# The TensorE loop that projects and transposes the value tiles, written out trip by trip, with two long calls re-wrapped

A Trainium2 kernel in raw Bass, reviewed for correctness before it was run.

## The reference

~~~python
import math
import jax, jax.numpy as jnp
from jax import lax
import numpy as np
D_MODEL = 2048
BATCH = 1
SEQ = 256
DEPTH = 1
DEC_BATCH = 8
DEC_SEQ = 8
PAST_LEN = 2048
PAGE_SIZE = 128
N_HEADS_ATTN = 8
HEAD_DIM_QK = 64
HEAD_DIM_V = 2 * HEAD_DIM_QK
ATTN_WIDTH = N_HEADS_ATTN * HEAD_DIM_V
CONV_WIDTH = D_MODEL - ATTN_WIDTH
CONV_GROUPS = 8
CONV_KERNEL = 31
D_FF = 5632
D_PLE = 256
Q_BLOCK = 128
RMS_EPS = 1e-6
LN_EPS = 1e-5
NEG_INF = -1e30
QK_COLS = N_HEADS_ATTN * 2 * HEAD_DIM_QK
IN_COLS = 2 * QK_COLS + ATTN_WIDTH + 2 * CONV_WIDTH
POOL_NUM, POOL_DEN = 5, 4
kernel_name = "hymba_diffattn_conformer_step"
def rms_norm(x, g):
    xf = x.astype(jnp.float32)
    y = xf * lax.rsqrt(jnp.mean(xf * xf, axis=-1, keepdims=True) + RMS_EPS)
    return (y * g).astype(x.dtype)
def group_layer_norm(x, g, b):
    xf = x.astype(jnp.float32).reshape(*x.shape[:-1], CONV_GROUPS, -1)
    mu = jnp.mean(xf, axis=-1, keepdims=True)
    var = jnp.mean(jnp.square(xf - mu), axis=-1, keepdims=True)
    y = ((xf - mu) * lax.rsqrt(var + LN_EPS)).reshape(x.shape)
    return (y * g + b).astype(x.dtype)
def swiglu(x, w_gate, w_up, w_down):
    return (jax.nn.silu(x @ w_gate) * (x @ w_up)) @ w_down
def alibi_slopes():
    return jnp.asarray(np.array([2.0 ** (-8.0 * (h + 1) / N_HEADS_ATTN) for h in range(N_HEADS_ATTN)], dtype=np.float32))
def alibi_bias(qpos, kpos):
    dist = (qpos[:, None] - kpos[None, :]).astype(jnp.float32)
    return jnp.where(dist[None] >= 0, -alibi_slopes()[:, None, None] * dist[None], NEG_INF)
def lambda_init(layer_idx):
    return 0.8 - 0.6 * math.exp(-0.3 * layer_idx)
def diff_weights(s, lam):
    p = jax.nn.softmax(s, axis=-1)
    return p[:, :, 0] - lam * p[:, :, 1]
def diff_attn_prompt(q, k, v, lam):
    b, s = q.shape[:2]
    nblk = s // Q_BLOCK
    scale = HEAD_DIM_QK ** -0.5
    kpos = jnp.arange(s)
    qb = q.reshape(b, nblk, Q_BLOCK, *q.shape[2:]).swapaxes(0, 1)
    def one_block(args):
        q_blk, i = args
        qpos = i * Q_BLOCK + jnp.arange(Q_BLOCK)
        sc = jnp.einsum('bqhmd,bkhmd->bhmqk', q_blk, k, preferred_element_type=jnp.float32) * scale
        w = diff_weights(sc + alibi_bias(qpos, kpos)[None, :, None], lam)
        return jnp.einsum('bhqk,bkhd->bqhd', w.astype(v.dtype), v, preferred_element_type=jnp.float32).astype(v.dtype)
    out = lax.map(one_block, (qb, jnp.arange(nblk)))
    return out.swapaxes(0, 1).reshape(b, s, N_HEADS_ATTN, HEAD_DIM_V)
def diff_attn_sample(q, k_new, v_new, k_past, v_past, lam):
    t = q.shape[1]
    p = k_past.shape[1]
    scale = HEAD_DIM_QK ** -0.5
    s_past = jnp.einsum('bqhmd,bkhmd->bhmqk', q, k_past, preferred_element_type=jnp.float32)
    s_new = jnp.einsum('bqhmd,bkhmd->bhmqk', q, k_new, preferred_element_type=jnp.float32)
    sc = jnp.concatenate([s_past, s_new], axis=-1) * scale
    qpos = p + jnp.arange(t)
    kpos = jnp.arange(p + t)
    w = diff_weights(sc + alibi_bias(qpos, kpos)[None, :, None], lam).astype(v_new.dtype)
    out = (jnp.einsum('bhqk,bkhd->bqhd', w[..., :p], v_past, preferred_element_type=jnp.float32)
           + jnp.einsum('bhqk,bkhd->bqhd', w[..., p:], v_new, preferred_element_type=jnp.float32))
    return out.astype(v_new.dtype)
def conformer_conv(c_in, conv_prev, w_dw, b_dw, g_cn, b_cn):
    a, g = jnp.split(c_in, 2, axis=-1)
    u = a * jax.nn.sigmoid(g)
    u_ext = jnp.concatenate([conv_prev.astype(u.dtype), u], axis=1)
    y = lax.conv_general_dilated(u_ext, w_dw[:, None, :].astype(u.dtype), window_strides=(1,), padding='VALID',
                                 dimension_numbers=('NWC', 'WIO', 'NWC'), feature_group_count=CONV_WIDTH) + b_dw
    y = jax.nn.silu(group_layer_norm(y, g_cn, b_cn))
    return y, u_ext[:, -(CONV_KERNEL - 1):]
def layer_forward(h, p_l, conv_prev, attend, layer_idx, W):
    b, s, _ = h.shape
    h = h + 0.5 * swiglu(rms_norm(h, W['g_ffn1']), W['w_ffn1_gate'], W['w_ffn1_up'], W['w_ffn1_down'])
    u = rms_norm(h, W['g_mix']) @ W['w_in']
    q = u[..., :QK_COLS].reshape(b, s, N_HEADS_ATTN, 2, HEAD_DIM_QK)
    k = u[..., QK_COLS:2 * QK_COLS].reshape(b, s, N_HEADS_ATTN, 2, HEAD_DIM_QK)
    v = u[..., 2 * QK_COLS:2 * QK_COLS + ATTN_WIDTH].reshape(b, s, N_HEADS_ATTN, HEAD_DIM_V)
    c_in = u[..., 2 * QK_COLS + ATTN_WIDTH:]
    lam_init = lambda_init(layer_idx)
    lam = (jnp.exp(jnp.sum(W['lambda_q1'].astype(jnp.float32) * W['lambda_k1'].astype(jnp.float32)))
           - jnp.exp(jnp.sum(W['lambda_q2'].astype(jnp.float32) * W['lambda_k2'].astype(jnp.float32))) + lam_init)
    o_attn = attend(q, k, v, lam)
    o_attn = (rms_norm(o_attn, W['g_subln']) * (1.0 - lam_init)).reshape(b, s, ATTN_WIDTH)
    o_conv, conv_new = conformer_conv(c_in, conv_prev, W['w_dw'], W['b_dw'], W['g_conv_norm'], W['b_conv_norm'])
    h = h + jnp.concatenate([o_attn, o_conv.astype(o_attn.dtype)], axis=-1) @ W['w_out']
    h = h + 0.5 * swiglu(rms_norm(h, W['g_ffn2']), W['w_ffn2_gate'], W['w_ffn2_up'], W['w_ffn2_down'])
    gate = jax.nn.sigmoid(rms_norm(h, W['g_ple']) @ W['w_ple_gate'])
    h = h + (p_l @ W['w_ple_proj']) * gate
    k_rows = k.reshape(b, s, N_HEADS_ATTN, 2 * HEAD_DIM_QK)
    return h, k_rows, v, conv_new
def setup_inputs(seed: int = 0) -> dict:
    key = jax.random.key(seed)
    ks = iter(jax.random.split(key, 40))
    f32 = jnp.float32
    n_pages = PAST_LEN // PAGE_SIZE
    n_pool = (DEC_BATCH * n_pages * POOL_NUM) // POOL_DEN
    def nrm(shape, scale=1.0):
        return jax.random.normal(next(ks), shape, f32) * scale
    def gain(shape):
        return 1.0 + nrm(shape, 0.05)
    page_table = jax.random.permutation(next(ks), n_pool)[:DEC_BATCH * n_pages].reshape(DEC_BATCH, n_pages).astype(jnp.int32)
    return {
        'x_prompt': nrm((BATCH, SEQ, D_MODEL)),
        'x_sample': nrm((DEC_BATCH, DEC_SEQ, D_MODEL)),
        'cache_k': nrm((DEPTH, n_pool, PAGE_SIZE, N_HEADS_ATTN, 2 * HEAD_DIM_QK)),
        'cache_v': nrm((DEPTH, n_pool, PAGE_SIZE, N_HEADS_ATTN, HEAD_DIM_V)),
        'state_conv': nrm((DEPTH, DEC_BATCH, CONV_KERNEL - 1, CONV_WIDTH)),
        'page_table': page_table,
        'p_prompt': nrm((DEPTH, BATCH, SEQ, D_PLE)),
        'p_sample': nrm((DEPTH, DEC_BATCH, DEC_SEQ, D_PLE)),
        'g_ffn1': gain((DEPTH, D_MODEL)),
        'w_ffn1_gate': nrm((DEPTH, D_MODEL, D_FF), D_MODEL ** -0.5),
        'w_ffn1_up': nrm((DEPTH, D_MODEL, D_FF), D_MODEL ** -0.5),
        'w_ffn1_down': nrm((DEPTH, D_FF, D_MODEL), D_FF ** -0.5),
        'g_mix': gain((DEPTH, D_MODEL)),
        'w_in': nrm((DEPTH, D_MODEL, IN_COLS), D_MODEL ** -0.5),
        'lambda_q1': nrm((DEPTH, HEAD_DIM_QK), 0.1),
        'lambda_k1': nrm((DEPTH, HEAD_DIM_QK), 0.1),
        'lambda_q2': nrm((DEPTH, HEAD_DIM_QK), 0.1),
        'lambda_k2': nrm((DEPTH, HEAD_DIM_QK), 0.1),
        'g_subln': gain((DEPTH, HEAD_DIM_V)),
        'w_dw': nrm((DEPTH, CONV_KERNEL, CONV_WIDTH), CONV_KERNEL ** -0.5),
        'b_dw': nrm((DEPTH, CONV_WIDTH), 0.01),
        'g_conv_norm': gain((DEPTH, CONV_WIDTH)),
        'b_conv_norm': nrm((DEPTH, CONV_WIDTH), 0.01),
        'w_out': nrm((DEPTH, D_MODEL, D_MODEL), D_MODEL ** -0.5),
        'g_ffn2': gain((DEPTH, D_MODEL)),
        'w_ffn2_gate': nrm((DEPTH, D_MODEL, D_FF), D_MODEL ** -0.5),
        'w_ffn2_up': nrm((DEPTH, D_MODEL, D_FF), D_MODEL ** -0.5),
        'w_ffn2_down': nrm((DEPTH, D_FF, D_MODEL), D_FF ** -0.5),
        'g_ple': gain((DEPTH, D_MODEL)),
        'w_ple_gate': nrm((DEPTH, D_MODEL, D_MODEL), D_MODEL ** -0.5),
        'w_ple_proj': nrm((DEPTH, D_PLE, D_MODEL), D_PLE ** -0.5),
        'g_final': gain((D_MODEL,)),
    }
def reference(x_prompt, x_sample, cache_k, cache_v, state_conv, page_table, p_prompt, p_sample,
              g_ffn1, w_ffn1_gate, w_ffn1_up, w_ffn1_down, g_mix, w_in,
              lambda_q1, lambda_k1, lambda_q2, lambda_k2, g_subln,
              w_dw, b_dw, g_conv_norm, b_conv_norm, w_out,
              g_ffn2, w_ffn2_gate, w_ffn2_up, w_ffn2_down,
              g_ple, w_ple_gate, w_ple_proj, g_final):
    n_pages = page_table.shape[1]
    past = n_pages * PAGE_SIZE
    h_p = x_prompt
    h_s = x_sample
    kp_l, vp_l, cp_l, ks_l, vs_l, cs_l = [], [], [], [], [], []
    for l in range(DEPTH):
        W = dict(g_ffn1=g_ffn1[l], w_ffn1_gate=w_ffn1_gate[l], w_ffn1_up=w_ffn1_up[l], w_ffn1_down=w_ffn1_down[l],
                 g_mix=g_mix[l], w_in=w_in[l],
                 lambda_q1=lambda_q1[l], lambda_k1=lambda_k1[l], lambda_q2=lambda_q2[l], lambda_k2=lambda_k2[l],
                 g_subln=g_subln[l], w_dw=w_dw[l], b_dw=b_dw[l], g_conv_norm=g_conv_norm[l], b_conv_norm=b_conv_norm[l],
                 w_out=w_out[l], g_ffn2=g_ffn2[l], w_ffn2_gate=w_ffn2_gate[l], w_ffn2_up=w_ffn2_up[l],
                 w_ffn2_down=w_ffn2_down[l], g_ple=g_ple[l], w_ple_gate=w_ple_gate[l], w_ple_proj=w_ple_proj[l])
        zero_conv = jnp.zeros((h_p.shape[0], CONV_KERNEL - 1, CONV_WIDTH), h_p.dtype)
        h_p, kp, vp, cp = layer_forward(h_p, p_prompt[l], zero_conv, diff_attn_prompt, l, W)
        k_past = cache_k[l][page_table].reshape(page_table.shape[0], past, N_HEADS_ATTN, 2, HEAD_DIM_QK)
        v_past = cache_v[l][page_table].reshape(page_table.shape[0], past, N_HEADS_ATTN, HEAD_DIM_V)
        attend_s = lambda q, k, v, lam, kpst=k_past, vpst=v_past: diff_attn_sample(q, k, v, kpst, vpst, lam)
        h_s, ksn, vsn, csn = layer_forward(h_s, p_sample[l], state_conv[l], attend_s, l, W)
        kp_l.append(kp); vp_l.append(vp); cp_l.append(cp)
        ks_l.append(ksn); vs_l.append(vsn); cs_l.append(csn)
    y_prompt = rms_norm(h_p, g_final)
    y_sample = rms_norm(h_s, g_final)
    k_prompt = jnp.stack(kp_l)
    v_prompt = jnp.stack(vp_l)
    conv_prompt = jnp.stack(cp_l)
    k_sample = jnp.stack(ks_l)
    v_sample = jnp.stack(vs_l)
    conv_sample = jnp.stack(cs_l)
    return (y_prompt, y_sample, k_prompt, v_prompt, conv_prompt, k_sample, v_sample, conv_sample)
_drawn_inputs = setup_inputs
def setup_inputs(seed=0):
    import zlib
    import numpy as np
    out = dict(_drawn_inputs(seed))
    spreads = {}
    factors = {'lambda_q1': 8.0,
     'g_subln': 2.792,
     'b_dw': 8.0,
     'g_conv_norm': 2.822,
     'b_conv_norm': 8.0,
     'g_ffn2': 3.656,
     'g_ple': 7.245}
    for name, (base, spread) in spreads.items():
        noise = np.random.default_rng([zlib.crc32(name.encode()), seed]).standard_normal(out[name].shape)
        drawn = base * np.exp(spread * noise) if base else spread * noise
        out[name] = __import__('jax').numpy.asarray(drawn.astype(out[name].dtype))
    for name, factor in factors.items():
        out[name] = (out[name] * factor).astype(out[name].dtype)
    return out
~~~

## The kernel before

This version passed the check below.

Parts that the change does not touch are left out, as marked.

~~~python
from contextlib import ExitStack
import numpy as np
import concourse.bass as bass
from concourse import mybir
F32 = mybir.dt.float32
F32R = mybir.dt.float32r
I32 = mybir.dt.int32
ALU = mybir.AluOpType
ACT = mybir.ActivationFunctionType
AX = mybir.AxisListType
P = 128
D = 2048
SEQ = 256
NB = 8
TS = 8
NTOK = SEQ + NB * TS
KD = D // P
DFF = 5632
FPC = 4
CHUNKS = DFF // P // FPC
HEADS = 8
QD = 64
PAGE = 128
PAST = 2048
PAGES = PAST // PAGE
NPOOL = 160
TAPS = 31
HIST = TAPS - 1
TAP_STEPS = TAPS + 1
PLE_K = 2
RMS_EPS = 1e-6
LN_EPS = 1e-5
LAM_INIT = 0.2
MASKED = -1e32
SLAB = 16
RAW = 4
FFN_SLABS = 12
N_FFN = CHUNKS * FFN_SLABS
N_IN = 40
S_FFN1 = 0
S_IN = S_FFN1 + N_FFN
S_OUT = S_IN + N_IN
S_FFN2 = S_OUT + KD
S_PLE = S_FFN2 + N_FFN
N_PLE = 2 + KD
SLABS_ALL = S_PLE + N_PLE
POOL_TILES = 4
KV_SLOTS = PAGES // 2
KCOLS = PAST + NB * TS
EV0 = 4
G_FFN1, G_MIX, G_FFN2, G_PLE, G_FINAL = (KD * i for i in range(5))
G_CN = KD * 5
B_CN = G_CN + 8
G_SUB = B_CN + 8
N_VEC = G_SUB + 1
def hymba_step(nc, x_t, slabs_ffn1, slabs_in, slabs_out, slabs_ffn2, slabs_ple, k_pool, v_pool, pages,
               state_ext, p_t, vecs, dw, lams, y_t, k_t, v_tok, conv_p, conv_s):
    ctx = ExitStack()
    with ctx:
# ... lines 60 to 62 left out
        ctx.enter_context(nc.sbuf_tensor("arena", [P, arena_bytes // 4], F32))
# ... lines 64 to 87 left out
        v_at = at[0]
        vtok = place("vtok", [P, 3, HEADS * P])
        u_p = place("u_p", [P, 8, HIST + SEQ])
        u_s = place("u_s", [P, 8, NB, HIST + TS])
# ... lines 92 to 121 left out
        S = place("S", [P, 2, KCOLS], offset=x_at)
        ET = place("ET", [P, 2, PAGES + 1, P], offset=x_at + 2 * KCOLS * 4)
# ... lines 124 to 158 left out
        p_at = v_at + 4 * KD * NTOK
        p_raw = place("p_raw", [P, PLE_K, NTOK], offset=p_at)
        p_hi = place("p_hi", [P, PLE_K, NTOK], F32R, offset=p_at + 4 * PLE_K * NTOK)
        p_lo = place("p_lo", [P, PLE_K, NTOK], F32R, offset=p_at + 8 * PLE_K * NTOK)
        bank = [ctx.enter_context(nc.psum_tensor(f"bank{i}", [P, 512], F32)) for i in range(8)]
        NORM = bank[7]
        K_BANK, T_BANK, O_BANK = bank[0:2], bank[2:4], bank[4:6]
        G_BANK, H_BANK = bank[6], bank[7]
        def sem(name):
            return ctx.enter_context(nc.semaphore(name))
# ... lines 169 to 206 left out
        v_turned = sem("v_turned")
        vtok_done = sem("vtok_done")
        v_used = sem("v_used")
        qb_ready = sem("qb_ready")
# ... lines 211 to 252 left out
        p_hi_done = sem("p_hi_done")
        p_done = sem("p_done")
        y_done = sem("y_done")
        y_pool = sem("y_pool")
        hg_done = sem("hg_done")
        N_SMALL = 2
# ... lines 259 to 261 left out
        X_OF = {0: X_FFN1, 1: X_IN, 2: X_FFN2, 3: X_PLE}
        GAINS = {0: G_FFN1, 1: G_MIX, 2: G_FFN2, 3: G_PLE}
        X_BUF = {0: (x_hi, x_lo), 1: (x_hi, x_lo), 2: (x2_hi, x2_lo), 3: (x_hi, x_lo)}
        OUT_ORDER = [11, 12, 13, 14, 15, 8, 9, 10] + list(range(HEADS))
        S_PARTS = ((SEQ, NTOK - TS), (NTOK - TS, NTOK))
        block = ctx.enter_context(nc.Block())
        @block.sync
        def _(sp):
# ... lines 270 to 279 left out
            for j in range(1, RAW):
                slab(slabs_ffn1, j, j, j, None)
            with sp.Fori(1, N_FFN // RAW) as i:
                for j in range(RAW):
                    slab(slabs_ffn1, 4 * i + j, S_FFN1 + 4 * i + j, j, "split")
            with sp.Fori(0, N_IN // RAW) as i:
                for j in range(RAW):
                    slab(slabs_in, 4 * i + j, S_IN + 4 * i + j, j, "split")
# ... lines 288 to 315 left out
            load_values(0, lambda g: keys_used(1, g))
            with sp.Fori(2, NB) as b:
                load_keys(b, lambda g: values_used(b - 2, g))
                load_values(b - 1, lambda g: keys_used(b, g))
            load_values(NB - 1, lambda g: values_used(NB - 2, g))
            for j in range(RAW):
                values_used(NB - 1, j + RAW)
                slab(slabs_out, j, S_OUT + j, j, None)
            with sp.Fori(1, KD // RAW) as i:
                for j in range(RAW):
                    slab(slabs_out, 4 * i + j, S_OUT + 4 * i + j, j, "split")
            with sp.Fori(0, N_FFN // RAW) as i:
                for j in range(RAW):
                    slab(slabs_ffn2, 4 * i + j, S_FFN2 + 4 * i + j, j, "split")
            with sp.Fori(0, N_PLE // RAW) as i:
                for j in range(RAW):
                    slab(slabs_ple, 4 * i + j, S_PLE + 4 * i + j, j, "split")
# ... lines 333 to 345 left out
        def _(pool):
# ... lines 347 to 357 left out
            nc.gpsimd.affine_select(out=ident[:, :], in_=ident[:, :], compare_op=ALU.not_equal, fill=1.0,
                                    base=0, pattern=[[-1, P]], channel_multiplier=1).then_inc(consts, 1)
            def sum_squares(norm, last=True):
                def add(n, u):
                    pool.wait_ge(sq_done, KD * norm + n + 1)
# ... lines 363 to 366 left out
                add(1, 1)
                with pool.Fori(1, KD // 2 - 1) as kk:
                    for u in range(2):
                        add(2 * kk + u, u)
# ... lines 371 to 384 left out
            def stage(b):
# ... lines 386 to 388 left out
                nc.gpsimd.tensor_copy(k_st[:, :], kT[:, bass.ds(b, 1), 0:SEQ].rearrange("p o n -> p (o n)"))
                nc.gpsimd.tensor_copy(v_st[:, :, :], vtok[:, 0:2, bass.ds(P * b, P)]).then_inc(staged, 1)
            pool.wait_ge(evacuated, E(S_IN + 15))
            pool.dma_start(k_t, kT[:, :, :]).then_inc(stored, 16)
            pool.wait_ge(vtok_done, HEADS)
            pool.dma_start(v_tok[0:SEQ, :].rearrange("(a p) n -> p a n", p=P), vtok[:, 0:2, :]).then_inc(stored, 16)
            pool.dma_start(v_tok[SEQ:NTOK, :], vtok[P - NB * TS:P, 2, :]).then_inc(stored, 16)
            pool.wait_ge(slab_done, S_OUT - 1)
            nc.gpsimd.memset(Qb[:, :, :], 0.0).then_inc(attc, 1)
            pool.wait_ge(attc, 1)
            queries(0)
            nc.gpsimd.iota(kpos[:, :], [[1, PAST]], base=-PAST, channel_multiplier=0,
                           allow_small_or_imprecise_dtypes=True).then_inc(attc, 1)
            stage(0)
            pool.wait_ge(slab_done, S_OUT)
            nc.gpsimd.memset(comb[:, :, :], 0.0)
            nc.gpsimd.memset(comb1[:, :, :], 0.0)
            nc.gpsimd.iota(kpos_p[:, 0:P], [[1, P]], base=0, channel_multiplier=-1,
                           allow_small_or_imprecise_dtypes=True)
            nc.gpsimd.iota(kpos_p[:, P:3 * P], [[1, 2 * P]], base=-P, channel_multiplier=-1,
                           allow_small_or_imprecise_dtypes=True)
            nc.gpsimd.iota(kpos_n[:, :], [[1, 120]], base=-56, channel_multiplier=0,
                           allow_small_or_imprecise_dtypes=True)
            nc.gpsimd.iota(trow_i[:, :], [[0, 1]], base=0, channel_multiplier=1).then_inc(attc, 1)
            pool.wait_ge(attc, 3)
# ... lines 414 to 448 left out
            iteration(0)
            with pool.Fori(1, NB) as b:
                iteration(b)
            pool.wait_ge(u_done, 8)
# ... lines 453 to 455 left out
            pool.wait_ge(conv_stored, 16 * 2)
            pool.dma_start(p_raw[:, :, :], p_t).then_inc(p_in, 16)
            for norm in (2, 3):
                sum_squares(norm)
            sum_squares(4, last=False)
            pool.wait_ge(hg_done, POOL_TILES)
            pool.wait_ge(r_done, 5)
# ... lines 463 to 465 left out
        def _(act):
# ... lines 467 to 520 left out
            def ffn(base, f_base, norm, lag):
                ffn_chunk(base, 0, f_base, lag=lag, norm_in=norm - 1)
                with act.Fori(1, CHUNKS - 1) as i:
                    ffn_chunk(base, i, f_base)
                ffn_chunk(base, CHUNKS - 1, f_base, norm=norm)
# ... lines 526 to 534 left out
            for j in range(4):
# ... lines 536 to 538 left out
                if j == 2:
                    root(1)
            with act.Fori(1, 4) as i:
                for j in range(4):
                    split_next(S_IN, i, j)
            with act.Fori(0, 2) as i:
                for j in range(4):
                    split_next(S_IN + 16, i, j)
                for j in range(4):
                    act.wait_ge(v_turned, 4 * i + j + 1)
                    nc.scalar.copy(vtok[:, :, bass.ds(P * (4 * i + j), P)],
                                   bank[4 + j][:, 0:3 * P].rearrange("p (a n) -> p a n", n=P)).then_inc(vtok_done, 1)
            def conv_in(i, last):
                for j in range(4):
                    if not (last and j == 3):
                        split_next(S_IN + 24, i, j)
                    if j % 2:
                        act.wait_ge(gated_done, 44 + 2 * i + j // 2 + 1)
                        nc.scalar.activation(sig[j // 2][:, :], gated[:, :], ACT.Sigmoid).then_inc(sig_done, 1)
            with act.Fori(0, 3) as i:
                conv_in(i, False)
            conv_in(3, True)
            def exp_scores(b):
                for half in range(2):
# ... lines 563 to 622 left out
            attention(0)
            with act.Fori(1, NB) as b:
                attention(b)
            conv_norm(NB - 1)
# ... lines 627 to 657 left out
            act.wait_ge(p_in, 16)
            nc.scalar.copy(p_hi[:, :, :], p_raw[:, :, :]).then_inc(p_hi_done, 1)
            ffn(S_FFN2, 44, 3, 0)
            for j in range(2):
# ... lines 662 to 664 left out
            def gates(i, first, last):
# ... lines 666 to 669 left out
                for j in range(4):
# ... lines 671 to 683 left out
                    if not (first and j == 0):
                        gate(j)
            gates(0, True, False)
            with act.Fori(1, 3) as i:
                gates(i, False, False)
            for k in range(POOL_TILES):
                nc.scalar.activation(h_g[:, k, :], h[:, k, :], ACT.Copy, scale=vec[:, G_FINAL + k:G_FINAL + k + 1]
                                     ).then_inc(hg_done, 1)
            gates(3, False, True)
            nc.scalar.activation(lam_s[0:1, 6:7], eps[0:1, 0:1], ACT.Sqrt)
            square(4, KD - 1, 1)
            root(4)
        @block.vector
        def _(dve):
# ... lines 698 to 702 left out
            def split(n):
                vt.tensor_tensor(w_lo[n % 2][:, :, :], raw[n % 4][:, :].rearrange("p (k n) -> p k n", n=P),
                                 w_hi[n % 2][:, :, :].bitcast(F32), ALU.subtract).then_inc(w_lo_done, 1)
            def split_halves(s, first):
                src = raw[0][:, :].rearrange("p (k n) -> p k n", n=P)
                for done, hi_sem, hi_n, k in ((half_lo, half_hi, 2 if s else 1, first),
                                              (w_lo_done, w_hi_done, s + 1, 8 - first)):
                    dve.wait_ge(hi_sem, hi_n)
                    vt.tensor_tensor(w_lo[0][:, k:k + 8, :], src[:, k:k + 8, :],
                                     w_hi[0][:, k:k + 8, :].bitcast(F32), ALU.subtract).then_inc(done, 1)
            def tile_of(t, n):
                return t[:, bass.ds(n, 1), :].rearrange("p o n -> p (o n)")
            def lower(norm, n):
                hi, lo = X_BUF[norm]
                dve.wait_ge(x_hi_done, X_OF[norm] + n + 1)
                vt.scalar_tensor_tensor(out=tile_of(lo, n), in0=tile_of(h, n),
                                        scalar=vec[:, bass.ds(GAINS[norm] + n, 1)],
                                        in1=tile_of(hi, n).bitcast(F32), op0=ALU.mult, op1=ALU.subtract
                                        ).then_inc(x_done, 1)
            def invert(norm):
# ... lines 723 to 725 left out
            def ffn_chunk(base, i, f_base, lag=None, norm_in=None, norm=None):
                s0 = base + FFN_SLABS * i
                def evacuate(j):
# ... lines 729 to 738 left out
                    else:
# ... lines 740 to 750 left out
                        vt.tensor_tensor(mid_lo[:, f, :], tmp[f % 2][:, :], mid_hi[:, f, :].bitcast(F32),
                                         ALU.subtract).then_inc(mid_done, 1)
                for j in range(FFN_SLABS):
                    split_next(base, 3 * i, j)
# ... lines 755 to 776 left out
            def ffn(base, f_base, norm, lag):
                ffn_chunk(base, 0, f_base, lag=lag, norm_in=norm - 1)
                with dve.Fori(1, CHUNKS - 1) as i:
                    ffn_chunk(base, i, f_base)
                ffn_chunk(base, CHUNKS - 1, f_base, norm=norm)
# ... lines 782 to 792 left out
            dve.wait_ge(lam_exp, 1)
            vt.tensor_tensor(lam_s[0:1, 4:5], lam_s[0:1, 3:4], lam_s[0:1, 2:3], ALU.subtract).then_inc(cchain, 1)
            dve.wait_ge(cchain, 4)
            vt.tensor_scalar(lam_s[0:1, 5:6], lam_s[0:1, 4:5], -LAM_INIT, None, ALU.add).then_inc(cchain, 1)
# ... lines 797 to 806 left out
            for i in range(2):
                for j in range(4):
# ... lines 809 to 813 left out
                    if i or j >= 2:
                        query_tile(i, j)
            with dve.Fori(0, 2) as i:
                for j in range(4):
                    split_next(S_IN + 8, i, j)
                    dve.wait_ge(slab_done, S_IN + 8 + 4 * i + j + 1)
                    vt.tensor_tensor(tile_of(kT, 4 * i + j), bank[j][:, 0:NTOK], rinv[:, :], ALU.mult
                                     ).then_inc(evacuated, 1)
            with dve.Fori(0, 2) as i:
                for j in range(4):
                    split_next(S_IN + 16, i, j)
# ... lines 825 to 850 left out
            dve.wait_ge(small_in, 16 * N_SMALL)
            conv_in(0, False)
            with dve.Fori(1, 3) as i:
                conv_in(i, False)
            conv_in(3, True)
            def tables():
                dve.wait_ge(attc, 4)
# ... lines 858 to 886 left out
            def maxima(b):
                dve.wait_ge(s_read, 10 * b + 10)
                for half in range(2):
                    vt.tensor_reduce(neg_max[:, half:half + 1], S[:, half, :], AX.X, ALU.max, negate=True
                                     ).then_inc(maxed, 1)
            def prompt_head(b):
# ... lines 893 to 897 left out
                dve.wait_ge(hs_done, 2 * b + 2)
                vt.tensor_reduce(head_max[:, 0, :], S_p[:, :, 0:P], AX.X, ALU.max, negate=True).then_inc(h_maxed, 1)
                vt.tensor_reduce(head_max[:, 1, :], S_p[:, :, P:3 * P], AX.X, ALU.max, negate=True).then_inc(h_maxed, 1)
            def prompt_weights(b):
                dve.wait_ge(h_exped, b + 1)
# ... lines 903 to 988 left out
            attention(0)
            with dve.Fori(1, NB) as b:
                attention(b)
            conv_center(NB - 1)
            conv_scale(NB - 1)
            conv_swish(NB - 1)
            head_scale(NB - 1)
            def sample_scale(part):
                c0, c1 = S_PARTS[part]
                dve.wait_ge(s_rms, part + 1)
                vt.reciprocal(s_norm[part][:, :, :], s_norm[part][:, :, :]).then_inc(s_r, 1)
                dve.wait_ge(s_r, part + 1)
                vt.scalar_tensor_tensor(out=oT[:, :, c0:c1], in0=oT[:, :, c0:c1], scalar=g_sub8[:, :],
                                        in1=s_norm[part][:, :, :], op0=ALU.mult, op1=ALU.mult).then_inc(s_done, 1)
            sample_scale(0)
            for n, k in enumerate(OUT_ORDER[:HEADS]):
                if k == 8:
                    out_store(NB - 1)
                dve.wait_ge(x_hi_done, X_OUT + n + 1)
                vt.tensor_tensor(x_lo[:, k, :], conv_y[:, k - HEADS, :], x_hi[:, k, :].bitcast(F32), ALU.subtract
                                 ).then_inc(x_done, 1)
            split_halves(S_OUT, 8)
            sample_scale(1)
            for hd in range(HEADS):
                dve.wait_ge(x_hi_done, X_OUT + HEADS + hd + 1)
                vt.tensor_tensor(x_lo[:, hd, :], oT[:, hd, :], x_hi[:, hd, :].bitcast(F32), ALU.subtract
                                 ).then_inc(x_done, 1)
            def out_tile(i, j):
                n = 4 * i + j
                split_next(S_OUT, i, j)
                dve.wait_ge(slab_done, S_OUT + n + 1)
                vt.scalar_tensor_tensor(out=tile_of(h, n), in0=bank[j][:, 0:NTOK], scalar=1.0, in1=tile_of(h, n),
                                        op0=ALU.mult, op1=ALU.add).then_inc(h_done, 1)
                dve.wait_ge(h_done, KD * 2 + n + 1)
                dve.sem_inc(evacuated, 1)
                lower(2, n)
            dve.wait_ge(stored, 16 * 3)
            with dve.Fori(0, 2) as i:
                for j in range(4):
                    out_tile(i, j)
            dve.wait_ge(conv_stored, 16 * 2)
            with dve.Fori(2, 4) as i:
                for j in range(4):
                    out_tile(i, j)
            dve.wait_ge(p_hi_done, 1)
            vt.tensor_tensor(p_lo[:, :, :], p_raw[:, :, :], p_hi[:, :, :].bitcast(F32), ALU.subtract).then_inc(p_done, 1)
            ffn(S_FFN2, 44, 3, 0)
            for t in range(2):
                split_next(S_PLE, 0, t)
                for q in range(8):
                    if q < 7:
                        dve.wait_ge(proj_mm, 7 * t + q + 1)
                    else:
                        dve.wait_ge(slab_done, S_PLE + t + 1)
                    vt.tensor_copy(proj[:, 8 * t + q, :], bank[q][:, 0:NTOK]).then_inc(proj_read, 1)
                dve.wait_ge(proj_read, 8 * t + 8)
                dve.sem_inc(evacuated, 1)
            def gates(i, first, last):
                s0 = S_PLE + 2 + 4 * i
                def gate(j):
                    n = 4 * i + j
                    dve.wait_ge(slab_done, s0 + j + 1)
                    vt.tensor_tensor(gated[:, :], bank[j][:, 0:NTOK], rinv[:, :], ALU.mult).then_inc(evacuated, 1)
                    dve.wait_ge(sig_done, 44 + 8 + 44 + n + 1)
                    vt.tensor_tensor(sig[j % 2][:, :], tile_of(proj, n), sig[j % 2][:, :], ALU.mult
                                     ).then_inc(silu_done, 1)
                    dve.wait_ge(silu_done, 88 + n + 1)
                    vt.tensor_tensor(tile_of(h, n), tile_of(h, n), sig[j % 2][:, :], ALU.add).then_inc(h_done, 1)
                for j in range(4):
                    if not (last and j == 3):
                        dve.wait_ge(w_hi_done, s0 + j + 2)
                        split(j + 3)
                    if first and j == 1:
                        invert(3)
                        gate(0)
                    if not (first and j == 0):
                        gate(j)
            gates(0, True, False)
            with dve.Fori(1, 3) as i:
                gates(i, False, False)
            gates(3, False, True)
            dve.wait_ge(rms_done, 5)
            vt.reciprocal(rinv[:, :], rms[:, :]).then_inc(r_done, 1)
            dve.wait_ge(r_done, 5)
            for k in range(POOL_TILES, KD):
                vt.scalar_tensor_tensor(out=proj[:, k, :], in0=h[:, k, :], scalar=vec[:, G_FINAL + k:G_FINAL + k + 1],
                                        in1=rinv[:, :], op0=ALU.mult, op1=ALU.mult).then_inc(y_done, 1)
        @block.tensor
        def _(pe):
            mm = nc.tensor.matmul
            def three(out, w2, t, xh, xl, start, stop):
                mm(out, w_hi[w2][:, t, :], xh, start=start, stop=False)
                mm(out, w_hi[w2][:, t, :], xl, start=False, stop=False)
                return mm(out, w_lo[w2][:, t, :], xh, start=False, stop=stop)
            def dense(s, j, b, order=range(KD), x_base=None, x=(x_hi, x_lo), half=None):
                pe.wait_ge(half_lo, half) if half else pe.wait_ge(w_lo_done, s + 1)
# ... lines 1085 to 1092 left out
            def sum_features(norm):
                pe.wait_ge(ssq_done, KD * norm + KD)
                mm(NORM[:, 0:NTOK], ones[:, :], ssq[:, :], start=True, stop=True).then_inc(norm_mm, 1)
            def ffn_chunk(base, i, f_base, norm, lag):
                s0 = base + FFN_SLABS * i
                first = isinstance(i, int)
                for j in range(8):
                    if not first:
                        pe.wait_ge(evacuated, E(s0 - 2) if j < 4 else E(s0 - 1))
                    elif base == S_FFN1:
                        pass
                    elif j < 4:
                        pe.wait_ge(evacuated, E(s0 - 4 + j))
                    if first and j == 7:
                        pe.wait_ge(rms_done, norm + 1)
                    dense(s0 + j, j, j, x_base=X_OF[norm] if first and j == 0 else None, x=X_BUF[norm],
                          half=1 if first and s0 + j == 0 else None)
                    if first and j == lag:
                        sum_features(norm)
                for d in range(4):
                    pe.wait_ge(w_lo_done, s0 + 8 + d + 1)
                    pe.wait_ge(evacuated, E(s0 + (3, 7, 8, 9)[d]))
                    for f in range(FPC):
                        if d == 0:
                            pe.wait_ge(mid_done, f_base + FPC * i + f + 1)
                        for q in range(4):
                            e = three(bank[(4 * d + q) % 8][:, 0:NTOK], d % 2, 4 * f + q,
                                      mid_hi[:, f, :], mid_lo[:, f, :], f == 0, f == FPC - 1)
                    e.then_inc(slab_done, 1)
            def ffn(base, f_base, norm, lag):
                ffn_chunk(base, 0, f_base, norm, lag)
                with pe.Fori(1, CHUNKS) as i:
                    ffn_chunk(base, i, f_base, norm, lag)
            pe.wait_ge(consts, 1)
            ffn(S_FFN1, 0, 0, 2)
            for j in range(4):
                pe.wait_ge(evacuated, E(S_IN - 2))
                dense(S_IN + j, j, j, x_base=X_IN if j == 0 else None)
                if j == 1:
                    pe.wait_ge(evacuated, E(S_IN - 1))
                    sum_features(1)
            with pe.Fori(1, 4) as i:
                for j in range(4):
                    pe.wait_ge(evacuated, E(S_IN + 4 * i + j - 4))
                    dense(S_IN + 4 * i + j, j, j)
            pe.wait_ge(consts, 2)
            with pe.Fori(0, 2) as i:
                for j in range(4):
                    pe.wait_ge(evacuated, E(S_IN + 16 + 4 * i + j - 4))
                    dense(S_IN + 16 + 4 * i + j, j, j)
                for j in range(4):
                    pe.wait_ge(evacuated, E(S_IN + 16 + 4 * i + j))
                    pe.wait_ge(vtok_done, 4 * i)
                    for a, t0 in enumerate((0, P, NTOK - P)):
                        e = nc.tensor.transpose(bank[4 + j][:, P * a:P * a + P], v_tmp[j][:, t0:t0 + P], ident[:, :])
                    e.then_inc(v_turned, 1)
            with pe.Fori(0, 4) as i:
                for j in range(4):
                    pe.wait_ge(evacuated, E(S_IN + 24 + 4 * i + (j - 4 if j % 2 else j - 3)))
                    dense(S_IN + 24 + 4 * i + j, j, j)
            pe.wait_ge(vtok_done, HEADS)
            pe.wait_ge(cchain, 5)
            mm(bank[7][:, 0:1], ones[0:1, :], lam_s[0:1, 5:6], start=True, stop=True).then_inc(lam_mm, 1)
            def keys(slot):
                return raw[slot][:, :].rearrange("p (g h k) -> p g h k", g=2, h=HEADS)
            def score(b, grp):
                for half in range(2):
                    idx = 2 * grp + half
                    if not (isinstance(b, int) and idx < 2):
                        pe.wait_ge(s_read, 10 * b + idx - 1)
                    for e2 in range(2):
                        slot = (2 * grp + e2) % RAW
                        if half == 0:
                            pe.wait_ge(kv_in[slot], 32 * kv_round(b, 2 * grp + e2))
                        for j in range(4):
                            e = mm(K_BANK[half][32 * j:32 * j + 32, 256 * e2:256 * e2 + 256],
                                   Qb[:, 4 * half + j, :], keys(slot)[:, :, 4 * half + j, :], start=True, stop=True)
                    e.then_inc(scored, 1)
            def kv_round(b, g):
                return g // 4 + 1 if isinstance(b, int) else 4 * b - 2 + g // 4 + 1
            def score_new(b):
                for half in range(2):
                    pe.wait_ge(s_read, 10 * b + 8 + half - 1)
                    for j in range(4):
                        e = mm(K_BANK[half][32 * j:32 * j + 32, 0:NB * TS], Qb[:, 4 * half + j, :],
                               kT[:, 4 * half + j, SEQ:NTOK], start=True, stop=True)
                    e.then_inc(scored, 1)
            def prompt_scores(b):
                pe.wait_ge(staged, b + 1)
                if isinstance(b, int):
                    pe.wait_ge(cchain, 12)
                else:
                    pe.wait_ge(ln_d, b)
                    pe.wait_ge(ln_rms, b)
                for m, out in enumerate((G_BANK, H_BANK)):
                    rows = slice(QD * m, QD * m + QD)
                    for cols, keys_n, qs in ((0, P, 0), (P, 2 * P, P)):
                        e = mm(out[:, cols:cols + keys_n], q_st[rows, qs:qs + P],
                               k_st[rows, 0:keys_n], start=True, stop=True)
                e.then_inc(h_scored, 1)
            def prompt_turn(b):
                pe.wait_ge(h_w, b + 1)
                for c in range(3):
                    e = nc.tensor.transpose(G_BANK[:, P * c:P * c + P], w_p[:, P * c:P * c + P], ident[:, :])
                e.then_inc(h_turned, 1)
            def prompt_pv(b):
                pe.wait_ge(h_wT, b + 1)
                mm(H_BANK[:, 0:P], v_st[:, 0, :], wT_p[:, 0:P], start=True, stop=True)
                mm(H_BANK[:, P:2 * P], v_st[:, 0, :], wT_p[:, P:2 * P], start=True, stop=False)
                mm(H_BANK[:, P:2 * P], v_st[:, 1, :], wT_p[:, 2 * P:3 * P], start=False, stop=True).then_inc(h_pv, 1)
            def turn(b, group):
                if group == 0:
                    pe.wait_ge(exped, 2 * b + 2)
                    if not isinstance(b, int):
                        pe.wait_ge(sub_rms, b)
                for idx in (2 * group, 2 * group + 1):
                    half, g = idx % 2, idx // 2
                    if not (isinstance(b, int) and idx < 2):
                        pe.wait_ge(et_done, 10 * b + idx - 1)
                    if g < 4:
                        for c in range(4):
                            e = nc.tensor.transpose(T_BANK[idx % 2][:, P * c:P * c + P],
                                                    S[:, half, 512 * g + P * c:512 * g + P * c + P], ident[:, :])
                    else:
                        e = nc.tensor.transpose(T_BANK[idx % 2][:, 0:P], S[:, half, KCOLS - P:KCOLS], ident[:, :])
                    e.then_inc(turned, 1)
            def weigh(b, pair):
                if pair == 0:
                    pe.wait_ge(et_done, 10 * b + 10)
                for g in (2 * pair, 2 * pair + 1):
                    slot = g % RAW
                    pe.wait_ge(kv_in[slot], 32 * (4 * b + 4 + g // 4 + 1) if not (isinstance(b, int) and b == NB - 1)
                               else 32 * (2 * KV_SLOTS * NB // RAW - 2 + g // 4 + 1))
                    for half in range(2):
                        for e2 in range(2):
                            for j in range(4):
                                e = mm(O_BANK[half][32 * j:32 * j + 32, 0:P],
                                       ET[:, half, 2 * g + e2, 32 * j:32 * j + 32],
                                       keys(slot)[:, e2, 4 * half + j, :], start=(g == 0 and e2 == 0), stop=False)
                    e.then_inc(v_used, 1)
            def weigh_new(b):
                for half in range(2):
                    for j in range(4):
                        e = mm(O_BANK[half][32 * j:32 * j + 32, 0:P],
                               ET[P - NB * TS:P, half, PAGES, 32 * j:32 * j + 32],
                               vtok[P - NB * TS:P, 2, P * (4 * half + j):P * (4 * half + j) + P], start=False, stop=True)
                e.then_inc(pv_done, 1)
            def combine(b):
                pe.wait_ge(o_read, 2 * b + 2)
                for half in range(2):
                    e = mm(O_BANK[0][:, 256 + 32 * half:288 + 32 * half], O_n[:, half, :],
                           comb[:, :, :].rearrange("p j q -> p (j q)"), start=True, stop=True)
                e.then_inc(comb_mm, 1)
            def conv_mean(b):
                pe.wait_ge(tapped, TAP_STEPS * b + TAP_STEPS)
                pe.wait_ge(s_tapped, TAPS * b + TAPS)
                pe.wait_ge(h_wT, b + 1)
                mm(G_BANK[:, 0:NTOK], ones[:, :], y_c[:, :], start=True, stop=True).then_inc(ln_mm, 1)
            def conv_var(b):
                pe.wait_ge(ln_sq, b + 1)
                pe.wait_ge(h_o, b + 1)
                mm(H_BANK[:, 0:NTOK], ones[:, :], tmp[0][:, :], start=True, stop=True).then_inc(ln_mm, 1)
            def head_sum(b):
                pe.wait_ge(et_done, 10 * b + 10)
                pe.wait_ge(sub_sqd, b + 1)
                mm(T_BANK[0][:, 0:SEQ], ones[:, :], sig[1][:, 0:SEQ], start=True, stop=True).then_inc(sub_mm, 1)
            def sample_sum(part, out):
                pe.wait_ge(s_sqd, part + 1)
                sq = s_norm[part][:, :, :].rearrange("p h n -> p (h n)")
                mm(out[:, 0:HEADS * (S_PARTS[part][1] - S_PARTS[part][0])], ones[:, :], sq, start=True, stop=True
                   ).then_inc(s_mm, 1)
            def attention(b):
                pe.wait_ge(qb_ready, 2 * b + 2)
                first = isinstance(b, int)
                if first:
                    pe.wait_ge(evacuated, E(S_OUT - 1))
                score(b, 0)
                if not first:
                    head_sum(b - 1)
                    conv_mean(b - 1)
                score(b, 1)
                if not first:
                    conv_var(b - 1)
                score(b, 2)
                prompt_scores(b)
                score(b, 3)
                score_new(b)
                if not first:
                    weigh(b - 1, 0)
                    weigh(b - 1, 1)
                prompt_turn(b)
# ... lines 1284 to 1296 left out
            attention(0)
            with pe.Fori(1, NB) as b:
                attention(b)
            head_sum(NB - 1)
# ... lines 1301 to 1311 left out
            for j in range(4):
                dense(S_OUT + j, j, j, order=OUT_ORDER, x_base=X_OUT if j == 0 else None,
                      half=2 if j == 0 else None)
            with pe.Fori(1, 4) as i:
                for j in range(4):
                    pe.wait_ge(evacuated, E(S_OUT + 4 * i + j - 4))
                    dense(S_OUT + 4 * i + j, j, j, order=OUT_ORDER)
            ffn(S_FFN2, 44, 2, 0)
            pe.wait_ge(p_done, 1)
            for t in range(2):
                pe.wait_ge(w_lo_done, S_PLE + t + 1)
                for q in range(8):
# ... lines 1324 to 1327 left out
                    for k in range(PLE_K):
                        e = three(bank[q][:, 0:NTOK], t % 2, PLE_K * q + k, p_hi[:, k, :], p_lo[:, k, :],
                                  k == 0, k == PLE_K - 1)
                    if q < 7:
                        e.then_inc(proj_mm, 1)
                e.then_inc(slab_done, 1)
            for j in range(4):
                pe.wait_ge(proj_read, 8 + j + 1)
                dense(S_PLE + 2 + j, j, j, x_base=X_PLE if j == 0 else None)
                if j == 0:
                    pe.wait_ge(proj_read, 16)
                    sum_features(3)
            with pe.Fori(1, 4) as i:
                for j in range(4):
                    s = S_PLE + 2 + 4 * i + j
                    pe.wait_ge(evacuated, E(s - 4))
                    dense(s, j, j)
            pe.wait_ge(ssq_done, KD * 4 + KD - 1)
            mm(NORM[:, 0:NTOK], ones[:, :], ssq[:, :], start=True, stop=False)
            pe.wait_ge(sq_done, KD * 4 + KD)
            mm(NORM[:, 0:NTOK], ones[:, :], tmp[1][:, :], start=False, stop=True).then_inc(norm_mm, 1)
def blocks(w, rows, cols):
    return w.reshape(rows, P, cols, P).transpose(0, 2, 1, 3)
# ... lines 1351 to 1363 left out
def kernel(**inp):
# ... lines 1365 to 1401 left out
    outs = {"y_t": (P, KD, NTOK), "k_t": (P, HEADS, NTOK), "v_tok": (NTOK, HEADS * P),
            "conv_p": (P, 8, HIST), "conv_s": (P, 8, NB, HIST + TS)}
    nc = bacc.Bacc("TRN2", target_bir_lowering=False, num_devices=1)
    args = {k: nc.dram_tensor(k, v.shape, mybir.dt.from_np(v.dtype), kind="ExternalInput").ap()
            for k, v in arrays.items()}
    args |= {k: nc.dram_tensor(k, s, F32, kind="ExternalOutput").ap() for k, s in outs.items()}
# ... lines 1408 to 1419 left out
~~~

## The change

The value section of the input projection takes only two trips on TensorE, so the register loop is replaced by a Python `range(2)` and every slab index and semaphore target becomes a constant. The wait that keeps the second group of transposes off banks 4 to 7 until ScalarE has copied the first group out is issued only on the second trip, where it means something. The `p_lo` subtraction and the `weigh_new` matmul are re-wrapped to a shorter line length, with their arguments kept.

~~~diff
--- before.py
+++ after.py
@@ -1030,9 +1030,10 @@
             with dve.Fori(2, 4) as i:
                 for j in range(4):
                     out_tile(i, j)
             dve.wait_ge(p_hi_done, 1)
-            vt.tensor_tensor(p_lo[:, :, :], p_raw[:, :, :], p_hi[:, :, :].bitcast(F32), ALU.subtract).then_inc(p_done, 1)
+            vt.tensor_tensor(p_lo[:, :, :], p_raw[:, :, :], p_hi[:, :, :].bitcast(F32), ALU.subtract
+                             ).then_inc(p_done, 1)
             ffn(S_FFN2, 44, 3, 0)
             for t in range(2):
                 split_next(S_PLE, 0, t)
                 for q in range(8):
@@ -1135,15 +1136,16 @@
                 for j in range(4):
                     pe.wait_ge(evacuated, E(S_IN + 4 * i + j - 4))
                     dense(S_IN + 4 * i + j, j, j)
             pe.wait_ge(consts, 2)
-            with pe.Fori(0, 2) as i:
+            for i in range(2):
                 for j in range(4):
                     pe.wait_ge(evacuated, E(S_IN + 16 + 4 * i + j - 4))
                     dense(S_IN + 16 + 4 * i + j, j, j)
                 for j in range(4):
                     pe.wait_ge(evacuated, E(S_IN + 16 + 4 * i + j))
-                    pe.wait_ge(vtok_done, 4 * i)
+                    if i:
+                        pe.wait_ge(vtok_done, 4)
                     for a, t0 in enumerate((0, P, NTOK - P)):
                         e = nc.tensor.transpose(bank[4 + j][:, P * a:P * a + P], v_tmp[j][:, t0:t0 + P], ident[:, :])
                     e.then_inc(v_turned, 1)
             with pe.Fori(0, 4) as i:
@@ -1234,9 +1236,10 @@
                 for half in range(2):
                     for j in range(4):
                         e = mm(O_BANK[half][32 * j:32 * j + 32, 0:P],
                                ET[P - NB * TS:P, half, PAGES, 32 * j:32 * j + 32],
-                               vtok[P - NB * TS:P, 2, P * (4 * half + j):P * (4 * half + j) + P], start=False, stop=True)
+                               vtok[P - NB * TS:P, 2, P * (4 * half + j):P * (4 * half + j) + P],
+                               start=False, stop=True)
                 e.then_inc(pv_done, 1)
             def combine(b):
                 pe.wait_ge(o_read, 2 * b + 2)
                 for half in range(2):
~~~

## The check

The check is the build for the chip, then a run in the instruction-level simulator with its race detector on. The run must end, and the outputs must be finite and agree with the reference within bounds. The ways it can end:

A. it passes
B. a data race: two accesses to the same memory (SBUF, PSUM or DRAM) that nothing orders, a PSUM bank conflict among them
C. a semaphore race: a wait that different increments can meet, or an increment or clear that is not ordered with a wait and can change what the wait sees
D. deadlock or hang: instructions wait on each other for ever, whether the build finds the cycle, the simulator stops, or the run times out
E. NaN or inf turns up in an output or on the way
F. wrong values: finite, but they differ from the reference by more than the check allows
G. a read of memory that was never written or still holds another tile's data, or an access out of bounds
H. the build refuses the kernel: no space, an operand or instruction that the hardware rules do not allow, or a check of the builder such as low-precision accumulation
I. the chip stops the program with an error

## The review, before the run

**Re-wrapped calls.** The `p_lo` subtraction keeps its operands, `ALU.subtract` and `.then_inc(p_done, 1)`. The `weigh_new` matmul keeps its slices and `start=False, stop=True`. Neither emits a different instruction.

**Dropped wait on trip 0.** The old `pe.wait_ge(vtok_done, 4 * i)` asked for 0 at `i = 0`. That is always true and orders nothing. The new `if i: pe.wait_ge(vtok_done, 4)` asks for the same 4 at `i = 1`.

**Banks 4–7, trip 0.**
- Their latest earlier users are the FFN1 down products and, in bank 7, `NORM` for norm 1.
- The FFN reads are covered by `pe.wait_ge(evacuated, E(S_IN - 1))`, which precedes `sum_features(1)`.
- ScalarE reads `NORM` in `root(1)`. VectorE inverts that result, and its input-projection evacuations multiply by `rinv`.
- The transposes wait on `evacuated` at `E(S_IN + 16 + j)`, which follows those evacuations. The removed zero wait was not part of this chain.

**Banks 4–7, trip 1.** ScalarE copies `bank[4 + j][:, 0:3 * P]` in the order j = 0..3, each copy adding 1 to `vtok_done`. Four means all four banks of trip 0 have been read, so the overwrite is ordered. ScalarE is the only visible incrementer, and the total is 8, which matches the later `pe.wait_ge(vtok_done, HEADS)`.

**Banks 0–3.** `E(S_IN + 16 + 4 * i + j - 4)` covers slabs S_IN+12..15 on trip 0 and S_IN+16..19 on trip 1. Each is the previous user of bank j. These are the values the loop register produced.

**Slab counts.** With CHUNKS = 11, S_IN = 132. The section covers slabs 148..155, so `w_lo_done` is awaited at 149..156. The weight buffer is j % 2, and 148 + 4i + j has the same parity as j. `slab_done` should still gain 8, since `dense` is called eight times.

**`v_turned`.** PE adds 4 per trip, and ScalarE waits for `4 * i + j + 1`, from 1 to 8. `v_tmp[j]` is rewritten by VectorE in its own unchanged loop, part of which is not shown. The event sequence it can wait on is unchanged.

**Deadlock.** ScalarE's trip 0 copies need only trip 0 transposes, which PE issues before it waits for `vtok_done` 4. Trip 1's `dense` calls come before that wait and need weight splits. ScalarE issues most of its share of those splits after the trip 0 copies, which are already satisfiable. No cycle appears.

**Integer against register arguments.** Some helpers branch on `isinstance(b, int)`, so handing them Python integers could change behaviour. `dense` takes its slab number as an integer in `dense(S_IN + j, j, j, ...)` and in the first four S_OUT calls. `E` is called with integers in `E(S_IN + 15)` and `E(S_OUT - 1)`. The visible part of `dense` branches on `half` alone, and `half` and `x_base` stay `None` here. Neither call carries a first-trip special case.

**Scope of `i`.** The next statement rebinds it with `pe.Fori(0, 4) as i`. No closure defined earlier reads this `i`.

**Loss of the back edge.** Both sides of the branch are PE work. The Trainium skill's TensorE page says matmuls start and complete in program order. Every cross-engine hazard here is ordered by semaphores.

**Shapes.** Three 128-column fp32 transposes fill 1536 bytes of a 2 KiB bank. `ident` is covered by `pe.wait_ge(consts, 2)`. Arithmetic and operand order are unchanged, so results should match the earlier version bit for bit.

**Least trust.** The hidden bodies of `dense` and `E` deserve it, since only an integer-dependent branch there could alter this section. Their other integer calls make that unlikely.

Chances: A 95%, B 1.5%, C 1%, D 1%, E 0.2%, F 0.5%, G 0.2%, H 0.5%, I 0.1%.

Forecast: A.

## The result

The version passed the check.

## Which parts matter

Each of these was run through the same check:

- the change without its part at lines 1034 to 1034 (from `vt.tensor_tensor(p_lo[:, :, :], p_raw[:, :, :], p_hi[:, :, :].bitcast(`) of the kernel before: passed the check
- the change without its part at lines 1145 to 1145 (from `pe.wait_ge(vtok_done, 4 * i)`) of the kernel before: passed the check
- the change without its part at lines 1238 to 1238 (from `vtok[P - NB * TS:P, 2, P * (4 * half + j):P * (4 * half + j) + P], sta`) of the kernel before: passed the check

## Why

The change leaves TensorE the same work and the same orderings. Two of the three edits only re-wrap a call, and the third replaces a two-trip register loop by two written-out trips.

**Trip 0, banks 4 to 7.** Here the old `pe.wait_ge(vtok_done, 4 * i)` asked for 0, which a count starting at zero always meets. What frees the banks stands earlier in code order. `pe.wait_ge(evacuated, E(S_IN - 1))` precedes `sum_features(1)`, so the last down products of FFN1 have been read. The later evacuations of the projection multiply by `rinv`, which depends on the norm read from bank 7. The transposes then wait for `pe.wait_ge(evacuated, E(S_IN + 16 + 4 * i + j))`.

**Trip 1, banks 4 to 7.** ScalarE reads `bank[4 + j][:, 0:3 * P]` and adds one to `vtok_done` per copy, four per trip. The new `pe.wait_ge(vtok_done, 4)` is the old value at `i = 1`. It says that all four copies of trip 0 are done before the first transpose of trip 1 overwrites a bank.

**Counts.** `v_turned` gains four per trip, and ScalarE waits for `4 * i + j + 1`, that is 1 to 8. `vtok_done` ends at 8, which both `pool.wait_ge(vtok_done, HEADS)` and the later TensorE wait ask for. With `S_IN` at 132 the section still takes slabs 148 to 155, and `4 * i + j` gives the same slab and event numbers as before.

**No cycle.** On trip 0 TensorE issues its four groups of transposes with no `vtok_done` wait in front of them. ScalarE's first four copies wait for 1 to 4 of `v_turned`, so they can finish. TensorE's wait for 4 comes later in its code, and the increments it needs come from those copies.

**Slips near this edit (not run): the first two would hang, the third might race.**
- A target of 5 on trip 1 would hang. TensorE would stand at the wait before its fifth group, while ScalarE's fifth copy waits for `v_turned` 5, which that group gives.
- `if not i` with target 4 would hang in the same way on trip 0, before the first group.
- Leaving the wait out on trip 1 would remove the one wait in the printed code that directly orders ScalarE's reads before the overwrite. ScalarE's trip 1 splits stand after its trip 0 copies and may order the two indirectly. That rests on the bodies of `split_next` and `dense`, which are left out.

**The runs with a part left out.** With the wait put back as `4 * i` inside the written-out loop, the check still passed. That confirms that the `if i:` guard is a tidy-up and that a wait for 0 is harmless there. Leaving out either re-wrap passed too, as it must, since neither changes an argument.

**What stays open.** No run put the register loop back while keeping the guard, and no run dropped the trip 1 wait. So the evidence does not show whether that wait is needed, and it gives no timing.

## On a chip

The pass shows the order in the simulator's model only. The Trainium skill's PSUM page says that TensorE writing a bank and quadrant while ScalarE reads it raises a collision error and mostly gives the reader wrong data, so on a chip the trip 1 transposes must come after ScalarE's trip 0 reads of banks 4 to 7, and the `vtok_done` wait is the direct order for that in the printed code. No chip run is shown.

## The review in hindsight

The forecast was right. The deciding step was to evaluate the changed wait at both trips: "The old `pe.wait_ge(vtok_done, 4 * i)` asked for 0 at `i = 0`", and the same 4 at `i = 1`. The run with that wait put back bears this out.

The deadlock paragraph set the trip 0 copies and transposes against the trip 1 wait in code order, which closes the likeliest way for such an edit to hang. Asking whether a Python integer could take another branch in a helper than a register value does was the proper doubt for this kind of change. The review answered it from other integer calls of `dense` and `E`, and marked the hidden bodies as the place of least trust.

It did not ask whether the trip 1 wait is also covered by ScalarE's order of copies and splits. The forecast did not depend on that.

## What to carry to other kernels

When a register loop is written out, evaluate every wait target and index at each trip and compare them with the old values; a `wait_ge` for 0 on a counter that starts at zero and is only incremented orders nothing, and the runs here passed with it and without it. For a wait kept on later trips, check that the increments it needs do not depend on work the waiting engine issues after it. Check also whether any helper treats a Python integer differently from a register value.
